# A change to a kernel

A Trainium2 kernel in raw Bass. Each change is traced through the code before it is run; then its result is given, and at the end why.

## The inputs

From the reference program:

~~~python
D_MODEL = 1024
BATCH = 1
SEQ = 512
DEPTH = 1
GRID_W = 64
CTX_LEN = 256
MIX_WIDTH = D_MODEL
HG_WIDTH = MIX_WIDTH // 2
HG_HEADS = 4
HG_KDIM = 128
HG_KEYS = HG_HEADS * HG_KDIM
HG_VDIM = HG_WIDTH // HG_HEADS
SC_WIDTH = MIX_WIDTH - HG_WIDTH
CONV_W = 3
CHUNK = 32
N_EXPERTS = 16
EC_CAPACITY = 2
EXPERT_DFF = 2 * D_MODEL
N_MOD = 6
EPS = 1e-6
IN_COLS = 3 * HG_KEYS + 2 * HG_WIDTH + 3 * SC_WIDTH
D_MIX = D_MODEL
HEAD_DIM = 64
RWKV_HEADS = 6
D_RWKV = RWKV_HEADS * HEAD_DIM
DECAY_LORA = 64
AAA_LORA = 64
GATE_LORA = 128
RWKV_LNX_EPS = 64e-5
MOBA_HEADS = 6
D_MOBA = MOBA_HEADS * HEAD_DIM
MOBA_BLOCK = 256
MOBA_TOPK = 3
MOBA_QCHUNK = 32
GMLP_GROUPS = 4
D_GMLP = GMLP_GROUPS * HEAD_DIM
GMLP_CHUNK = 128
D_FF = ((8 * D_MODEL // 3 + 255) // 256) * 256
NORM_EPS = 1e-6
A_COLS = 3 * D_RWKV + DECAY_LORA + AAA_LORA + GATE_LORA
B_COLS = 3 * D_MOBA
C_COLS = 2 * D_GMLP
D_IN = A_COLS + B_COLS + C_COLS
_first_inputs = second_inputs
_narrow_inputs = second_inputs
def setup_inputs(seed=0):
    out = dict(first_inputs(seed))
    for name, value in second_inputs(seed + 1).items():
        if name != "x":
            out[name + "_2"] = value
    for name, value in third_inputs(seed + 2).items():
        if name != "x":
            out[name + "_3"] = value
    return out
def setup_inputs(seed=0):
    import zlib
    import numpy as np
    out = dict(_drawn_inputs(seed))
    spreads = {}
    factors = {}
    for name, (base, spread) in spreads.items():
        noise = np.random.default_rng([zlib.crc32(name.encode()), seed]).standard_normal(out[name].shape)
        drawn = base * np.exp(spread * noise) if base else spread * noise
        out[name] = jnp.asarray(drawn.astype(out[name].dtype))
    for name, factor in factors.items():
        out[name] = (out[name] * factor).astype(out[name].dtype)
    return out
~~~

## The kernel

This version passes the check below. Parts that the changes do not touch are left out, as marked.

~~~python
from contextlib import ExitStack
import numpy as np
import concourse.bass as bass
from concourse import mybir
F32 = mybir.dt.float32
U32 = mybir.dt.uint32
I32 = mybir.dt.int32
ALU = mybir.AluOpType
ACT = mybir.ActivationFunctionType
AX = mybir.AxisListType
P = 128
D = 1024
T = 512
TC = 256
KD = D // P
# ... lines 16 to 20 left out
EXPERTS = 16
# ... lines 22 to 26 left out
NFF2 = 22
HEADS3 = 8
TAPS3 = 31
NFF3 = 32
INV_LEVELS = 7
WT = 32
RING = 3
EXP_CHUNKS = 3 * D * DFF1 // (P * P * WT)
PRODUCTS = [
# ... lines 36 to 57 left out
CHUNK0, BANK0 = {}, {}
_c = _b = 0
for _name, _f, _k, _banks in PRODUCTS:
    CHUNK0[_name], BANK0[_name] = _c, _b
# ... lines 62 to 65 left out
VECTORS = [
# ... lines 67 to 71 left out
    ("mix_pre3", 8), ("q_norm", 3), ("kv_norm", 2), ("conv3", 248), ("conv_b", 8), ("ln3_g", 8),
    ("ln3_b", 8), ("b_pw2", 8), ("mix_post3", 8), ("mlp_pre3", 8), ("mlp_post3", 8),
]
CONSTANTS = [
# ... lines 76 to 82 stand in the diff
    for name, n in parts:
        out[name] = (at, n)
        at += n
# ... lines 86 to 88 left out
class Semaphores:
# ... lines 90 to 95 left out
    def next(self, reader, name, step=1):
        self.seen[reader, name] = self.seen.get((reader, name), 0) + step
        return self.seen[reader, name]
def three_blocks(nc, x_in, ctx_in, vec_in, const_in, levels_in, pos_in, w_in, out):
    with ExitStack() as stack:
        S = Semaphores(nc, stack)
        sb = lambda name, shape, dt=F32: stack.enter_context(nc.sbuf_tensor(name, shape, dt))
        ring = sb("ring", [P, RING, WT, P])
        X = sb("X", [P, KD, T])
        H = sb("H", [P, KD, T])
        A = sb("A", [P, ARENA, T])
        vec = sb("vec", [P, NV])
        con = sb("con", [P, NC])
        small = sb("small", [P, 512])
        PS = stack.enter_context(nc.psum_tensor("PS", [P, 8, T], F32))
        def vcol(name, j, n=1):
            return vec[:, VOFF[name][0] + j:VOFF[name][0] + j + n]
        def ccol(name, j=0, n=1):
# ... lines 114 to 123 stand in the diff
        SMX = small[:, 192:204].rearrange("p (a t) -> p a t", t=TT)
        AFF = small[:, 256:320].rearrange("p (t e) -> p t e", e=EXPERTS)
        ICOL, GCOL = small[:, 204:212], small[:, 212:220]
        SLOT = small[:, 204:220].rearrange("p (c j) -> p c j", c=2)
        TOPV, TOPI = small[0:16, 320:384], small[0:16, 384:448]
        TOPU = small[:, 448:512].bitcast(U32)[0:16, :]
        def drained(eng, name, f):
            g = BANK0[name] + f
            eng.wait_ge(S[f"drained{g % 4}"], g // 4 + 1)
        def all_drained(eng, name, banks):
            for f in range(max(0, banks - 4), banks):
                drained(eng, name, f)
        def product_ready(eng, name, f):
            g = BANK0[name] + f
            eng.wait_ge(S["product"], g + 1)
            return PS[:, g % 4, :], S[f"drained{g % 4}"]
        def open_bank(name, f):
            g = BANK0[name] + f
            if g >= 4:
                nc.tensor.wait_ge(S[f"drained{g % 4}"], bank_uses(name, f))
            return PS[:, g % 4, :]
        def bank_uses(name, f):
            return (BANK0[name] + f) // 4
        def weight_tile(name, n, wide=1):
            g = CHUNK0[name] + n // WT
            if n % WT == 0:
                nc.tensor.wait_ge(S[f"loaded{g % RING}"], 16 * (g // RING + 1))
            v = ring[:, g % RING, n % WT:n % WT + wide, :]
            return v.rearrange("p a b -> p (a b)") if wide > 1 else v[:, 0, :]
        def products(name, fs, k_tiles, moving, out_width=T, tile0=0):
            begun = False
            for f in fs:
                bank = open_bank(name, f)
                for k in range(k_tiles):
                    n = tile0 + (f - fs[0]) * k_tiles + k
                    mm = nc.tensor.matmul(bank[:, 0:out_width], weight_tile(name, n), moving(k),
                                          start=k == 0, stop=k == k_tiles - 1)
                    begun = begun or n % WT == 0
                    if begun and k < k_tiles - 1:
# ... lines 163 to 177 stand in the diff
                            mm = nc.tensor.matmul(PS[:, b, :], ring[:, g % RING, j * k_tiles + k, :], moving(k),
                                                  start=k == 0, stop=k == k_tiles - 1)
# ... lines 180 to 195 stand in the diff
        def norm_squares(act, src, sq, n):
            for k in range(n):
                nc.scalar.activation(sq(k), src(k), ACT.Square).then_inc(S["squared"], 1)
        def norm_sum(pe, sq, n, bank, stat=None):
            for k in range(n):
                pe.wait_ge(S["squared"], S.next("pe", "squared"))
                mm = nc.tensor.matmul(bank, ones if stat is None else stat, sq(k), start=k == 0, stop=k == n - 1)
            mm.then_inc(S["summed"], 1)
        def norm_power(act, bank, r, width, eps_col=None, scale=None):
            act.wait_ge(S["summed"], S.next("act", "summed"))
            link(act, "act", nc.scalar.activation(r, bank, ACT.Ln, bias=eps if eps_col is None else eps_col,
                                                  scale=1.0 / width))
            nc.scalar.activation(r, r, ACT.Exp, scale=-0.5).then_inc(S["rstd"], 1)
        a = lambda n: A[:, n, :]
        Q, GB, ZF, I1, G1, GC, V1 = 0, 4, 8, 16, 20, 24, 28
        CZ = A[:, 32:38, :].rearrange("p a t -> p (a t)")
# ... lines 212 to 224 left out
        def first_sync(sp):
            sp.dma_start(vec[:, :], vec_in).then_inc(S["inputs"], 16)
            sp.dma_start(con[:, :], const_in).then_inc(S["inputs"], 16)
            sp.dma_start(X[:, :, :], x_in).then_inc(S["inputs"], 16)
            sp.dma_start(CX, ctx_in).then_inc(S["inputs"], 16)
            for g in range(RING):
                sp.dma_start(ring[:, g, :, :], w_in[g].rearrange("p (a b) -> p a b", b=P)).then_inc(S[f"loaded{g}"], 16)
# ... lines 232 to 250 left out
        def first_tensor(pe):
# ... lines 252 to 320 left out
            pe.wait_ge(S["h_ready"], S.next("pe", "h_ready"))
# ... lines 322 to 326 left out
            for k in range(8):
                bank = open_bank("tok1", k)
                for tt in range(TT):
                    mm = nc.tensor.transpose(bank[:, tt * P:(tt + 1) * P], H[:, k, tt * P:(tt + 1) * P], ident)
                    if k == tt == 0:
                        mm.then_inc(S["chunk_used"], 1)
                mm.then_inc(S["product"], 1)
# ... lines 334 to 339 left out
            nc.tensor.transpose(PS[0:CAP, 7, 64:64 + EXPERTS], TOPV, ident[0:EXPERTS, 0:EXPERTS]).then_inc(S["top_t"], 1)
# ... lines 341 to 344 left out
            all_drained(pe, "tok1", 8)
            pe.wait_ge(S["pick"], 1)
            for k in range(8):
                gather_tile(pe, k)
# ... lines 349 to 355 stand in the diff
        KI = (a(45), a(46))
        KE = (a(47), a(48))
        KET = (a(49), a(50))
# ... lines 359 to 556 left out
        YS = A[:, 14:16, :].rearrange("p a t -> p (a t)")
        PUT = A[:, 16, :]
# ... lines 559 to 564 left out
        def gather_tile(pe, k, i=None):
            half = k // 4
            if k % 4 == 0 and i is not None:
                pe.wait_ge(S["comb_out"], i * 8 + (7 + half))
            for tt in range(TT):
                mm = nc.tensor.matmul(PS[:, 2 + half, k % 4 * P:(k % 4 + 1) * P], HTOK[:, tt, k * P:(k + 1) * P],
                                      PICK[:, tt, :], start=tt == 0, stop=tt == TT - 1)
            if k % 4 == 3:
                mm.then_inc(S["gath"], 1)
        def combine_tile(pe, k, i):
            if k == 0:
                pe.wait_ge(S["y_out"], i * 2 + 1)
                pe.wait_ge(S["put"], i + 1)
            if k < 2:
                pe.wait_ge(S["gath_out"], i * 2 + (k + 1))
            else:
                pe.wait_ge(S["comb_out"], i * 8 + (k - 1))
            nc.tensor.matmul(PS[:, 2 + k % 2, :], YS[:, k * P:(k + 1) * P], PUT, start=True, stop=True
                             ).then_inc(S["comb"], 1)
        def expert_chunks(i, n):
            return i * (2 * EXP_CHUNKS) + (CHUNK0["experts"] + 1 + n)
        def experts_tensor(pe):
            pe.sem_inc(S["hid_turned"], 4)
            g0 = CHUNK0["experts"]
            with pe.Fori(0, EXPERTS // 2) as i:
                for b in range(2):
                    at = lambda per, n: i * (2 * per) + (b * per + n)
                    chunk = [12 * b]
                    def arrive():
# ... lines 594 to 601 left out
                        pe.wait_ge(S[f"loaded{g % RING}"], i * (24 // RING * 16) + 16 * (g // RING + 1))
# ... lines 603 to 625 left out
                    for c in range(4):
                        for k in range(8):
# ... lines 628 to 636 left out
                            if k % 4 == 3:
                                mm.then_inc(S["chunk_used"], 1)
# ... lines 639 to 645 left out
        def experts_act(act):
            act.sem_inc(S["silu"], 2)
            act.sem_inc(S["turned_out"], 2)
            with act.Fori(0, EXPERTS // 2) as i:
                for b in range(2):
                    at = lambda per, n: i * (2 * per) + (b * per + n)
                    def turned(c):
                        act.wait_ge(S["hid_turned"], at(4, c + 5))
                        if c == 0:
                            act.wait_ge(S["chunk_used"], expert_chunks(i, EXP_CHUNKS * b))
                        nc.scalar.activation(HT[:, 4 * c:4 * c + 4, :].rearrange("p a b -> p (a b)"),
                                             PS[:, 4 + c % 2, 0:4 * CAP], ACT.Copy).then_inc(S["turned_out"], 1)
                    for c in range(4):
                        act.wait_ge(S["chunk_used"], expert_chunks(i, EXP_CHUNKS * b + 2 * c + 2))
                        act.wait_ge(S["hid"], at(4, c + 1))
                        nc.scalar.activation(SG[c % 2], PS[0:CAP, c % 2, :], ACT.Silu).then_inc(S["silu"], 1)
# ... lines 662 to 664 left out
                act.wait_ge(S["gath"], i * 2 + 4)
                gathered_act(act)
        def gathered_act(act):
            for half in range(2):
                nc.scalar.activation(XS[:, 4 * half:4 * half + 4, :].rearrange("p k s -> p (k s)"), PS[:, 2 + half, :],
                                     ACT.Copy).then_inc(S["gath_out"], 1)
        def combined_dve(dve, k, i):
            dve.wait_ge(S["comb"], i * 8 + (k + 1))
            nc.vector.scalar_tensor_tensor(X[:, k, :], PS[:, 2 + k % 2, :], MOD[:, 40 + k, 0:1], X[:, k, :], ALU.mult, ALU.add
                                           ).then_inc(S["comb_out"], 1)
        def experts_dve(dve):
            dve.sem_inc(S["hid"], 2)
            with dve.Fori(0, EXPERTS // 2) as i:
                for b in range(2):
                    at = lambda per, n: i * (2 * per) + (b * per + n)
# ... lines 680 to 698 left out
                    dve.wait_ge(S["chunk_used"], expert_chunks(i, EXP_CHUNKS * (b + 1)))
# ... lines 700 to 703 left out
        def first_act(act):
            act.wait_ge(S["inputs"], 64)
            nc.scalar.activation(SILU_C.rearrange("p a b -> p (a b)"), vcol("c2", 0, 16), ACT.Silu).then_inc(S["silu_c"], 1)
# ... lines 707 to 712 left out
            nc.scalar.activation(OMLB, LB, ACT.Identity, scale=-1.0, bias=ccol("ones", 0)).then_inc(S["lb"], 1)
            for e, (f, w) in enumerate(WIN1):
                if on_act(f):
                    bank, done = product_ready(act, "win1", e)
                    func = ACT.Copy if f < 4 else ACT.Silu if f >= 16 else ACT.Sigmoid
                    dst = CZ[:, (f - 4) * TC:(f - 3) * TC] if w else a(dest1(f))
                    nc.scalar.activation(dst, bank[:, 0:TC] if w else bank, func).then_inc(done, 1)
                if f == 11 and w:
                    act.wait_ge(S["cgate"], 1)
                    nc.scalar.activation(CL, CF, ACT.Ln).then_inc(S["clog"], 1)
                if f == 3:
                    act.wait_ge(S["crem"], 1)
                    nc.scalar.activation(CF, CF, ACT.Exp).then_inc(S["cexp"], 1)
# ... lines 726 to 731 left out
            for k in range(8):
                drained(act, "wout1", k)
                nc.scalar.activation(H[:, k, :], X[:, k, :], ACT.Square).then_inc(S["squared"], 1)
# ... lines 735 to 738 left out
            for k in range(8):
                bank, done = product_ready(act, "tok1", k)
                nc.scalar.activation(HTOK[:, :, k * P:(k + 1) * P], bank.rearrange("p (a b) -> p a b", b=P), ACT.Copy
                                     ).then_inc(done, 1)
# ... lines 743 to 752 stand in the diff
                u, y, z = a(GC + k), a(GB + k), a(V1 + k)
                link(dve, "dve", nc.vector.tensor_tensor(u, u, z, ALU.mult))
                link(dve, "dve", nc.vector.tensor_scalar(z, u, vcol("conv1", 4 + k), None, ALU.mult))
                link(dve, "dve", nc.vector.scalar_tensor_tensor(grid(z)[:, :, 1:], grid(u)[:, :, :-1], vcol("conv1", k),
# ... lines 757 to 760 left out
        def first_dve(dve):
            dve.wait_ge(S["inputs"], 64)
            nc.vector.tensor_tensor(LBD, vcol("lb", 0, 8), vcol("lb", 8, 8), ALU.subtract).then_inc(S["lb_diff"], 1)
# ... lines 764 to 781 left out
            for dst, src, r, w in ((H, X, RX, 0), (HC, CX, RC, 1)):
                dve.wait_ge(S["rstd"], S.next("dve", "rstd"))
# ... lines 784 to 789 left out
            for e, (f, w) in enumerate(WIN1):
                if not on_act(f):
                    bank, done = product_ready(dve, "win1", e)
                    dst = CZ[:, (f - 4) * TC:(f - 3) * TC] if w else a(dest1(f))
# ... lines 794 to 806 left out
                v = nc.vector.tensor_tensor_scan(c(CF, b), ccol("onerow", 0, TC), c(CL, b), 0.0, ALU.mult, ALU.add)
# ... lines 808 to 825 left out
            for k in range(8):
                bank, done = product_ready(dve, "wout1", k)
# ... lines 828 to 868 left out
            nc.vector.memset(IDX[:, 2 * T:2 * T + 2 * CAP], -1.0)
            nc.vector.memset(PUT, 0.0).then_inc(S["put"], 1)
            nc.vector.memset(YS, 0.0).then_inc(S["y_out"], 1)
            for half in range(2):
# ... lines 873 to 897 stand in the diff
                if k not in waited:
                    pe.wait_ge(S["h_ready"], base + k + 1)
# ... lines 900 to 914 stand in the diff
                    nc.vector.scalar_tensor_tensor(H[:, k, :], H[:, k, :], vcol(gain, k), R2, ALU.mult, ALU.mult
                                                   ).then_inc(S["scaled"], 1)
                if k:
                    dve.wait_ge(S["scaled"], S.next("dve", "scaled"))
                    nc.vector.tensor_tensor(X[:, k - 1, :], X[:, k - 1, :], H[:, k - 1, :], ALU.add
# ... lines 920 to 928 stand in the diff
        def attention_tensor(pe, s, heads, parts, v_tok, rows):
            def score(h, qt):
                n = (qt + 1) * P
# ... lines 932 to 979 left out
        def attention_dve(dve, s, heads, scale):
# ... lines 981 to 986 left out
            for u in range(TT * heads):
# ... lines 988 to 992 left out
                nc.vector.tensor_scalar(ANM[:, u:u + 1], AMX[:, u:u + 1], -scale, None, ALU.mult).then_inc(S[s + "max"], 1)
# ... lines 994 to 999 left out
        GVTOK = A[:, 39:41, :].rearrange("p a t -> p (a t)").rearrange("p (t c) -> p t c", t=TT)
        WS = a(41)
        GSQ = (a(42), a(43))
# ... lines 1003 to 1010 stand in the diff
            mm.then_inc(S["g_mean"], 1)
            norm_sum(pe, lambda k: GSQ[k], 2, PS[:, 5, :])
# ... lines 1013 to 1027 left out
            pe.wait_ge(S["m_vtok"], 3)
            pe.wait_ge(S["g_out"], 2)
            attention_tensor(pe, "m_", HEADS2, moba_parts, lambda h, kt: MVTOK[:, kt, 64 * h:64 * h + 64], half64)
# ... lines 1031 to 1045 stand in the diff
            for j in range(2):
                act.wait_ge(S["g_centre"], j + 1)
                nc.scalar.activation(GSQ[j], a(MG + j), ACT.Square).then_inc(S["squared"], 1)
            norm_power(act, PS[:, 5, :], a(44), 2 * P)
# ... lines 1050 to 1053 left out
            for j in range(3):
                act.wait_ge(S["m_v"], j + 1)
                nc.scalar.activation(MVTOK[:, :, j * P:(j + 1) * P], as_tiles(PS[:, 1 + j, :]), ACT.Copy
# ... lines 1057 to 1073 stand in the diff
                                    ccol("le", 0, P).unsqueeze(1).to_broadcast([P, 4, P]), ALU.mult)
            all_drained(dve, "win2", 24)
            dve.wait_ge(S["g_mean"], 1)
# ... lines 1077 to 1079 left out
            dve.wait_ge(S["rstd"], S.next("dve", "rstd"))
# ... lines 1081 to 1085 left out
            for j in range(2):
                link(dve, "dve", nc.vector.tensor_tensor(as_tiles(GSQ[j]), as_tiles(PS[:, 4 + j, :]),
                                                         vcol("bs", j * P, P).unsqueeze(1).to_broadcast([P, TT, P]), ALU.add))
# ... lines 1089 to 1101 stand in the diff
        C = float(np.exp(-0.5))
        MID, END = P // 2 - 1, P - 1
        SW, LL, KK = (22, 23, 24), (25, 26, 27), (28, 29, 30)
        EX = ((37, 38, 39), (40, 41, 42), (43, 44, 45))
        BI, KX = (46, 47, 48), (KT2, KT2 + 1, KT2 + 2)
# ... lines 1107 to 1117 left out
        def rwkv_tensor(pe):
            pe.wait_ge(S["lora_in"], 2)
            for f in range(6):
                bank = open_bank("lora2", f)
                rows = slice(0, 64) if f < 3 else slice(64, 128)
                nc.tensor.matmul(bank, vec[rows, VOFF["w2a2"][0] + f % 3 * P:VOFF["w2a2"][0] + (f % 3 + 1) * P],
                                 A[rows, LO, :], start=True, stop=True).then_inc(S["product"], 1)
            for p in range(3):
                pe.wait_ge(S["squared"], S.next("pe", "squared"))
# ... lines 1127 to 1224 left out
        def rwkv_act(act):
# ... lines 1226 to 1228 left out
            for f in range(6):
                bank, done = product_ready(act, "lora2", f)
                dst, b = (SW[f], "w0") if f < 3 else (BI[f - 3], "a0")
# ... lines 1232 to 1268 left out
        def rwkv_dve(dve):
# ... lines 1270 to 1309 left out
            for m in range(24):
                dve.wait_ge(S["within"], m + 1)
                src = PS[:, m % 4, :].rearrange("p (q t) -> p q t", q=4)
                dst = SC2[m // 4][:, m % 4, :, :]
# ... lines 1314 to 1365 left out
            for p in range(3):
                y = a(KX[p])
                dve.wait_ge(S["rstd"], S.next("dve", "rstd"))
                link(dve, "dve", nc.vector.scalar_tensor_tensor(y, y, vcol("lnx_g", p), a(34 + p), ALU.mult, ALU.mult))
                link(dve, "dve", nc.vector.scalar_tensor_tensor(y, y, vcol("lnx_b", p), a(37 + p), ALU.add, ALU.add))
            for p in range(3):
                bank, done = product_ready(dve, "gate2", p)
                nc.vector.tensor_tensor(a(RT + p), a(KX[p]), bank, ALU.mult).then_inc(done, 1)
            for p in range(3):
                drained(dve, "gate2", p)
# ... lines 1376 to 1380 left out
        TWO_PI = (6.28125, 8117 / 2.0 ** 22, float(2 * np.pi - 6.28125 - 8117 / 2.0 ** 22))
        ROUND = 1.5 * 2.0 ** 23
        full = lambda h: slice(0, P)
# ... lines 1384 to 1391 stand in the diff
            products("uqkv3", range(12), 3, lambda k: a(CQ + k))
            products("uqkv3", range(12, 20), 2, lambda k: a(CKV + k), tile0=36)
            for f in range(20, 28):
# ... lines 1395 to 1400 left out
                mm.then_inc(S["product"], 1)
            all_drained(pe, "uqkv3", 28)
            for j in range(5):
                src = KROPE if j == 4 else QR + j
                mm = nc.tensor.matmul(PS[:, (4, 5, 6, 7, 0)[j], :], ccol("swap", 0, P), a(src), start=True, stop=True)
                if j == 0:
                    mm.then_inc(S["chunk_used"], 1)
# ... lines 1408 to 1414 left out
            for k in range(8):
                pe.wait_ge(S["conv"], k + 1)
                mm = nc.tensor.matmul(PS[:, 4, :], ones, a(GLU_B + k), start=k == 0, stop=k == 7)
            mm.then_inc(S["conv_mean"], 1)
            norm_sum(pe, lambda k: a(GLU_A + k), 8, PS[:, 5, :])
            pe.wait_ge(S["conv_act"], 8)
# ... lines 1421 to 1435 stand in the diff
                drained(act, "win3a", f)
                nc.scalar.activation(a(24 + f), a(f), ACT.Square).then_inc(S["squared"], 1)
            norm_power(act, PS[:, 5, :], a(30), 3 * P)
# ... lines 1439 to 1442 left out
            for f in range(0, 28):
                if f % 2 == 0:
                    bank, done = product_ready(act, "uqkv3", f)
                    nc.scalar.activation(third_uqkv(f), bank, ACT.Copy).then_inc(done, 1)
            attention_act(act, "l_", HEADS3, 192 ** -0.5, lambda h: a(QN + h), full)
            for k in range(8):
                bank, done = product_ready(act, "wo3", k)
                nc.scalar.activation(a(YA + k), bank, ACT.Copy).then_inc(done, 1)
            for f in range(30):
                bank, done = product_ready(act, "win3b", f)
                dst = a(8 + f) if f < 14 else a(GA3 + f - 14) if f < 22 else a(GC3 + f - 22)
                nc.scalar.activation(dst, bank, ACT.Copy if f < 6 else ACT.Sigmoid).then_inc(done, 1)
            for k in range(8):
                act.wait_ge(S["conv_centre"], k + 1)
                nc.scalar.activation(a(GLU_A + k), a(GLU_B + k), ACT.Square).then_inc(S["squared"], 1)
            norm_power(act, PS[:, 5, :], R2, D)
# ... lines 1459 to 1477 stand in the diff
            for dst, shift in ((SIN, 0.0), (COS, 0.25)):
                link(dve, "dve", nc.vector.tensor_scalar(a(NUM), a(ANG), 1 / (2 * np.pi), shift, ALU.mult, ALU.add))
                link(dve, "dve", nc.vector.tensor_scalar(a(NUM), a(NUM), ROUND, ROUND, ALU.add, ALU.subtract))
# ... lines 1481 to 1484 left out
                nc.vector.tensor_scalar(a(dst), a(dst), -3.1415925, None, ALU.max).then_inc(S["angles"], 1)
            dve.wait_ge(S["rotary"], 1)
            link(dve, "dve", nc.vector.tensor_scalar(a(SIN), a(SIN), ccol("sgn", 0), None, ALU.mult))
            for base, n, r, gain in ((CQ, 3, 30, "q_norm"), (CKV, 2, 31, "kv_norm")):
                dve.wait_ge(S["rstd"], S.next("dve", "rstd"))
# ... lines 1490 to 1492 left out
            for f in range(28):
                if f % 2:
                    bank, done = product_ready(dve, "uqkv3", f)
                    nc.vector.tensor_copy(third_uqkv(f), bank).then_inc(done, 1)
# ... lines 1497 to 1504 left out
            for k0 in range(0, 8, 2):
                for k in (k0, k0 + 1):
                    drained(dve, "win3b", 6 + k)
# ... lines 1508 to 1530 left out
            dve.wait_ge(S["rstd"], S.next("dve", "rstd"))
# ... lines 1532 to 1534 left out
            for k in range(8):
                bank, done = product_ready(dve, "pw3", k)
                nc.vector.scalar_tensor_tensor(a(GC3 + k), bank, vcol("b_pw2", k), a(GC3 + k), ALU.add, ALU.mult
# ... lines 1538 to 1549 stand in the diff
        block = stack.enter_context(nc.Block())
# ... lines 1551 to 1559 stand in the diff
            second_tensor(pe)
            third_tensor(pe)
        @block.scalar
        def _(act):
# ... lines 1564 to 1567 left out
        def _(dve):
# ... lines 1569 to 1572 left out
        def _(pool):
# ... lines 1574 to 1609 left out
    return np.concatenate(out, axis=0)
# ... lines 1611 to 1636 left out
    return np.ascontiguousarray(np.concatenate([col[name] for name, _ in VECTORS], axis=1))
def constants():
# ... lines 1639 to 1649 left out
    c = {
        "ident": f(row == colm), "ones": f(np.ones((P, P))), "ones64": f(row // 64 == colm // 64),
        "le": f(row <= colm), "lt": f(row < colm),
        "blk_le": f((row // 32 == colm // 32) & (row <= colm)),
        "blk_ge": f((row // 32 == colm // 32) & (row >= colm)),
        "future": f(np.where(colm > row, -1e30, 0.0)), "swap": f(swap),
# ... lines 1656 to 1665 stand in the diff
    c = np.concatenate([c[name] for name, _ in CONSTANTS], axis=1)
    return np.ascontiguousarray(c), f(np.concatenate(level + levelt, axis=1))
def kernel(**inputs):
# ... lines 1669 to 1684 left out
~~~

## The check

Each version is built for the chip and then run in the instruction-level simulator with its race detector on. The run must end, and the outputs must be finite and agree with the reference within bounds. A version can fail by a data race, a semaphore race, a deadlock, NaN or inf, wrong values, a read of memory that it has not written, or a refusal by the build. The simulator fills memory that was never written with NaN and refuses most reads of bytes that still belong to an earlier tile.

## Change 1, to the kernel above

~~~diff
--- before.py
+++ after.py
@@ -76,7 +76,7 @@
     ("ident", 128), ("ones", 128), ("ones64", 128), ("le", 128), ("lt", 128), ("future", 128),
     ("swap", 128), ("eps", 4), ("invf", 1), ("sgn", 1),
     ("blk_le", 128), ("blk_ge", 128), ("iota", 512), ("reset", 512), ("tok", 4), ("own16", 16),
-    ("vblk", 4), ("onerow", 512),
+    ("vblk", 4), ("onerow", 512), ("mean", 128),
 ]
 def offsets(parts):
     at, out = 0, {}
@@ -114,10 +114,12 @@
             return con[:, COFF[name][0] + j:COFF[name][0] + j + n]
         ident, ones, ones64 = ccol("ident", 0, P), ccol("ones", 0, P), ccol("ones64", 0, P)
         eps = ccol("eps", 0)
+        mean = ccol("mean", 0, P)
         MOD = small[:, 0:96].rearrange("p (m w) -> p m w", w=2)
         GM = small[:, 96:112].rearrange("p (k w) -> p k w", w=2)
         GF = small[:, 112:120]
         LB, OMLB = small[:, 120:128], small[:, 128:136]
+        GAIN12 = small[:, 136:144]
         SILU_C = small[:, 136:152].rearrange("p (k w) -> p k w", w=2)
         DEC = small[:, 152:184].rearrange("p (b n) -> p b n", n=NCHUNK1)
         LBD = small[:, 184:192]
@@ -163,15 +165,15 @@
                         mm.then_inc(S["chunk_used"], 1)
                         begun = False
                 mm.then_inc(S["product"], 1)
-        def products_loop(name, moving, rounds, k_tiles=8):
+        def products_loop(name, moving, rounds, f0=0, k_tiles=8):
             per = WT // k_tiles
-            assert (RING * per) % 4 == 0 or rounds == 1
+            assert (RING * per) % 4 == 0 and f0 % per == 0
             with nc.tensor.Fori(0, rounds) as i:
                 for s in range(RING):
-                    g = CHUNK0[name] + s
+                    g = CHUNK0[name] + f0 // per + s
                     nc.tensor.wait_ge(S[f"loaded{g % RING}"], i * 16 + 16 * (g // RING + 1))
                     for j in range(per):
-                        f = s * per + j
+                        f = f0 + s * per + j
                         b = (BANK0[name] + f) % 4
                         nc.tensor.wait_ge(S[f"drained{b}"], i * (RING * per // 4) + bank_uses(name, f))
                         for k in range(k_tiles):
@@ -180,16 +182,29 @@
                             if j == k == 0:
                                 mm.then_inc(S["chunk_used"], 1)
                         mm.then_inc(S["product"], 1)
-        def linear(name, moving):
-            _, nf, _, _ = next(p for p in PRODUCTS if p[0] == name)
-            per_round = RING * WT // 8
-            rounds = nf // per_round
+        def first_products(pe, name, raw, sums, norm_at=5):
+            base = S.next("pe", "raw", 8) - 8
+            banks = [open_bank(name, f) for f in range(4)]
+            for k in range(8):
+                pe.wait_ge(S["raw"], base + k + 1)
+                for f in range(4):
+                    mm = nc.tensor.matmul(banks[f], weight_tile(name, 8 * f + k), raw(k), start=k == 0, stop=k == 7)
+                    if k == f == 0:
+                        mm.then_inc(S["chunk_used"], 1)
+                    if k == 7:
+                        mm.then_inc(S["product"], 1)
+                if k == norm_at:
+                    for n, tile in enumerate(sums):
+                        pe.wait_ge(S["sumsq"], S.next("pe", "sumsq"))
+                        nc.tensor.matmul(PS[:, 5 + n, :], mean, tile, start=True, stop=True).then_inc(S["mean"], 1)
+        def other_products(name, moving, nf):
+            rounds = (nf - 4) // (RING * WT // 8)
+            f0 = 4 + rounds * (RING * WT // 8)
             if rounds > 1:
-                products_loop(name, moving, rounds)
-                rest = range(rounds * per_round, nf)
-                products(name, rest, 8, moving, tile0=rounds * per_round * 8)
+                products_loop(name, moving, rounds, f0=4)
+                products(name, range(f0, nf), 8, moving, tile0=8 * f0)
             else:
-                products(name, range(nf), 8, moving)
+                products(name, range(4, nf), 8, moving, tile0=32)
         def link(eng, engine, ins):
             ins.then_inc(S[f"{engine}_step"], 1)
             eng.wait_ge(S[f"{engine}_step"], S.next(engine, f"{engine}_step"))
@@ -349,7 +364,6 @@
             experts_tensor(pe)
             for k in range(8):
                 combine_tile(pe, k, EXPERTS // 2)
-            norm_sum(pe, lambda k: H[:, k, :], 8, PS[:, 5, :])
         TF, LF, PR, CU, RE = a(32), a(33), a(34), a(35), a(36)
         TK = (a(37), a(38))
         QD = (a(41), a(42), a(43), a(44))
@@ -743,10 +757,6 @@
             act.wait_ge(S["gath"], 2)
             gathered_act(act)
             experts_act(act)
-            for k in range(8):
-                act.wait_ge(S["comb_out"], 4 * EXPERTS + k + 1)
-                nc.scalar.activation(H[:, k, :], X[:, k, :], ACT.Square).then_inc(S["squared"], 1)
-            norm_power(act, PS[:, 5, :], a(52), D)
         def convolution_dve(dve):
             grid = lambda t: t.rearrange("p (r w) -> p r w", w=GRID_W)
             for k in range(4):
@@ -873,25 +883,22 @@
                 v = nc.vector.tensor_copy(IDX[:, half * T:(half + 1) * T], PS[:, 4 + half, :])
             link(dve, "dve", v)
             experts_dve(dve)
+            nc.vector.tensor_tensor(GAIN12, vcol("norm_final", 0, 8), vcol("pre_mix", 0, 8), ALU.mult
+                                    ).then_inc(S["gain12"], 1)
             for k in range(8):
                 combined_dve(dve, k, EXPERTS // 2)
             dve.wait_ge(S["comb_out"], 4 * EXPERTS + 8)
-            dve.wait_ge(S["rstd"], S.next("dve", "rstd"))
-            for k in range(8):
-                nc.vector.scalar_tensor_tensor(X[:, k, :], X[:, k, :], vcol("norm_final", k), a(52), ALU.mult, ALU.mult
-                                               ).then_inc(S["x_new"], 1)
         DUMMYC = small[:, 252:253]
         R2 = a(52)
         LEVELS = con[:, COFF["blk_le"][0]:COFF["blk_le"][0] + 2 * INV_LEVELS * P]
         level = lambda n, turned: LEVELS[:, (turned * INV_LEVELS + n) * P:(turned * INV_LEVELS + n + 1) * P]
         as_tiles = lambda v: v.rearrange("p (a b) -> p a b", b=P)
-        def pre_norm_act(act):
+        def pre_norm_act(act, gain, raw):
             for k in range(8):
                 act.wait_ge(S["x_new"], S.next("act", "x_new"))
-                nc.scalar.activation(H[:, k, :], X[:, k, :], ACT.Square).then_inc(S["squared"], 1)
-            norm_power(act, PS[:, 5, :], R2, D)
-        def pre_norm_tensor(pe):
-            norm_sum(pe, lambda k: H[:, k, :], 8, PS[:, 5, :])
+                nc.scalar.activation(raw(k), X[:, k, :], ACT.Identity, scale=vcol(gain, k)).then_inc(S["raw"], 1)
+                nc.scalar.activation(H[:, k, :], X[:, k, :], ACT.Square).then_inc(S["xsq"], 1)
+            power_act(act)
         def normed_input(pe):
             base, waited = S.next("pe", "h_ready", 8) - 8, set()
             def tile(k):
@@ -900,15 +907,44 @@
                     waited.add(k)
                 return H[:, k, :]
             return tile
-        def pre_norm_dve(dve, gain):
+        def square_sum_dve(dve, sq, each):
+            base = S.next("dve", "xsq", 8 * each) - 8 * each
+            add = lambda to, of: nc.vector.tensor_tensor(sq(to), sq(to), sq(of), ALU.add)
+            for k in range(0, 8, 2):
+                dve.wait_ge(S["xsq"], base + each * (k + 2))
+                v = add(k, k + 1)
+            link(dve, "dve", v)
+            add(0, 2)
+            link(dve, "dve", add(4, 6))
+            add(0, 4).then_inc(S["sumsq"], 1)
+        def power_act(act):
+            nc.scalar.preload_act_table(ACT.Ln)
+            act.wait_ge(S["mean"], S.next("act", "mean"))
+            link(act, "act", nc.scalar.activation(R2, PS[:, 5, :], ACT.Ln, bias=eps))
+            nc.scalar.activation(R2, R2, ACT.Exp, scale=-0.5).then_inc(S["rstd"], 1)
+        def pre_norm_dve(dve, raw):
+            square_sum_dve(dve, lambda k: H[:, k, :], 1)
             dve.wait_ge(S["rstd"], S.next("dve", "rstd"))
             for k in range(8):
-                nc.vector.scalar_tensor_tensor(H[:, k, :], X[:, k, :], vcol(gain, k), R2, ALU.mult, ALU.mult
-                                               ).then_inc(S["h_ready"], 1)
-        def post_norm_dve(dve, name, gain):
+                nc.vector.tensor_tensor(H[:, k, :], raw(k), R2, ALU.mult).then_inc(S["h_ready"], 1)
+        def first_out_dve(dve, name, f, dst):
+            bank, done = product_ready(dve, name, f)
+            return nc.vector.tensor_tensor(dst, bank, R2, ALU.mult).then_inc(done, 1)
+        def post_norm_tensor(pe, sq):
+            pe.wait_ge(S["msum"], S.next("pe", "msum"))
+            nc.tensor.matmul(PS[:, 5, :], mean, sq(0), start=True, stop=False)
+            pe.wait_ge(S["msq"], S.next("pe", "msq", 8))
+            nc.tensor.matmul(PS[:, 5, :], mean, sq(7), start=False, stop=True).then_inc(S["mean"], 1)
+        def post_norm_dve(dve, name, gain, sq):
             for k in range(8):
                 bank, done = product_ready(dve, name, k)
+                dve.wait_ge(S["msq"], S.next("dve", "msq"))
                 nc.vector.tensor_copy(H[:, k, :], bank).then_inc(done, 1)
+                if 0 < k < 6:
+                    link(dve, "dve", nc.vector.tensor_tensor(sq(0), sq(0), sq(k), ALU.add))
+                elif k == 6:
+                    nc.vector.tensor_tensor(sq(0), sq(0), sq(k), ALU.add).then_inc(S["msum"], 1)
+            drained(dve, name, 7)
             dve.wait_ge(S["rstd"], S.next("dve", "rstd"))
             for k in range(9):
                 if k < 8:
@@ -920,9 +956,50 @@
                                             ).then_inc(S["x_new"], 1)
         def post_norm_act(act, name, sq):
             for k in range(8):
-                drained(act, name, k)
-                nc.scalar.activation(sq(k), H[:, k, :], ACT.Square).then_inc(S["squared"], 1)
-            norm_power(act, PS[:, 5, :], R2, D)
+                bank, _ = product_ready(act, name, k)
+                nc.scalar.activation(sq(k), bank, ACT.Square).then_inc(S["msq"], 1)
+            power_act(act)
+        def block1_norms_act(act):
+            act.wait_ge(S["gain12"], 1)
+            for k in range(8):
+                act.wait_ge(S["comb_out"], 4 * EXPERTS + k + 1)
+                nc.scalar.activation(RAW(k), X[:, k, :], ACT.Identity, scale=GAIN12[:, k:k + 1]).then_inc(S["raw"], 1)
+                nc.scalar.activation(H[:, k, :], X[:, k, :], ACT.Square).then_inc(S["xsq"], 1)
+                nc.scalar.activation(a(32 + k), X[:, k, :], ACT.Square, scale=vcol("norm_final", k)).then_inc(S["xsq"], 1)
+            S.next("act", "x_new", 8)
+            nc.scalar.preload_act_table(ACT.Ln)
+            act.wait_ge(S["mean"], S.next("act", "mean", 2))
+            nc.scalar.activation(R2, PS[:, 6, :], ACT.Ln, bias=ccol("eps", 3))
+            link(act, "act", nc.scalar.activation(a(50), PS[:, 5, :], ACT.Ln, bias=eps))
+            nc.scalar.activation(R2, R2, ACT.Exp, scale=-0.5).then_inc(S["rstd"], 1)
+            nc.scalar.activation(a(50), a(50), ACT.Exp, scale=-0.5).then_inc(S["rstd"], 1)
+        def block1_norms_dve(dve):
+            base = S.next("dve", "xsq", 16) - 16
+            add = lambda t: nc.vector.tensor_tensor(t[0], t[0], t[1], ALU.add)
+            one, two = lambda j, k: (H[:, j, :], H[:, k, :]), lambda j, k: (a(32 + j), a(32 + k))
+            for k in range(0, 8, 2):
+                dve.wait_ge(S["xsq"], base + 2 * k + 4)
+                add(one(k, k + 1))
+                v = add(two(k, k + 1))
+            link(dve, "dve", v)
+            add(one(0, 2))
+            add(two(0, 2))
+            add(one(4, 6))
+            link(dve, "dve", add(two(4, 6)))
+            link(dve, "dve", add(two(0, 4)))
+            add(one(0, 4)).then_inc(S["sumsq"], 1)
+            dve.wait_ge(S["sumsq"], S.next("dve", "sumsq"))
+            nc.vector.scalar_tensor_tensor(a(32), H[:, 0, :], eps, a(32), ALU.mult, ALU.add).then_inc(S["sumsq"], 1)
+            dve.wait_ge(S["rstd"], S.next("dve", "rstd"))
+            for k in range(8):
+                nc.vector.tensor_tensor(H[:, k, :], RAW(k), R2, ALU.mult).then_inc(S["h_ready"], 1)
+        def block1_out_dve(dve):
+            dve.wait_ge(S["rstd"], S.next("dve", "rstd"))
+            for k in range(8):
+                nc.vector.scalar_tensor_tensor(X[:, k, :], X[:, k, :], vcol("norm_final", k), a(50), ALU.mult, ALU.mult
+                                               ).then_inc(S["x_new"], 1)
+        RAW = lambda k: a(24 + k)
+        RAW3 = lambda k: a(32 + k)
         PROB = A[:, 24:28, :]
         PT_ = (A[:, 28:32, :], A[:, 32:36, :])
         AMX, ANM, ASUM, AREC = (small[:, 256 + 32 * j:288 + 32 * j] for j in range(4))
@@ -1003,8 +1080,8 @@
         MIX2 = [RT, RT + 1, RT + 2, MQ, MQ + 1, MQ + 2, MU, MU + 1]
         moba_parts = lambda h: [(A[half64(h), MQ + h // 2, :], A[half64(h), MK + h // 2, :])]
         def second_tensor(pe):
-            pre_norm_tensor(pe)
-            linear("win2", normed_input(pe))
+            first_products(pe, "win2", RAW, (H[:, 0, :], a(32)))
+            other_products("win2", normed_input(pe), 24)
             all_drained(pe, "win2", 24)
             for j in range(2):
                 mm = nc.tensor.matmul(PS[:, 4, :], ones, a(MG + j), start=j == 0, stop=j == 1)
@@ -1031,15 +1108,15 @@
             rwkv_tensor(pe)
             pe.wait_ge(S["mixed2"], PAIRS2)
             products("wout2", range(8), 8, lambda k: a(MIX2[k]))
-            norm_sum(pe, lambda k: a(24 + k), 8, PS[:, 5, :])
-            pre_norm_tensor(pe)
-            linear("ffin2", normed_input(pe))
+            post_norm_tensor(pe, RAW)
+            first_products(pe, "ffin2", RAW, (H[:, 0, :],))
+            other_products("ffin2", normed_input(pe), 2 * NFF2)
             all_drained(pe, "ffin2", 2 * NFF2)
             products("ffout2", range(8), NFF2, lambda k: a(k))
-            norm_sum(pe, lambda k: a(24 + k), 8, PS[:, 5, :])
+            post_norm_tensor(pe, RAW)
         def second_act(act):
-            pre_norm_act(act)
-            for f in range(24):
+            block1_norms_act(act)
+            for f in range(4, 24):
                 if f >= 20 or f % 2:
                     bank, done = product_ready(act, "win2", f)
                     nc.scalar.activation(a(f), bank, ACT.Gelu_apprx_tanh if f >= 20 else ACT.Copy).then_inc(done, 1)
@@ -1057,17 +1134,25 @@
                                      ).then_inc(S["m_vtok"], 1)
             attention_act(act, "m_", HEADS2, 64 ** -0.5, lambda h: A[half64(h), MQ + h // 2, :], half64)
             rwkv_act(act)
-            post_norm_act(act, "wout2", lambda k: a(24 + k))
-            pre_norm_act(act)
-            for j in range(NFF2):
+            post_norm_act(act, "wout2", RAW)
+            pre_norm_act(act, "pre_ffn", RAW)
+            for j in range(2):
+                drained(act, "ffin2", 2 * j)
+                nc.scalar.activation(a(22 + j), a(22 + j), ACT.Silu).then_inc(S["gate_early"], 1)
+            for j in range(2, NFF2):
                 bank, done = product_ready(act, "ffin2", 2 * j)
-                if j >= 2:
+                if j < 4:
+                    act.wait_ge(S["hid_early"], j - 1)
+                else:
                     drained(act, "ffin2", 2 * j - 3)
                 nc.scalar.activation(a(22 + j % 2), bank, ACT.Silu).then_inc(done, 1)
-            post_norm_act(act, "ffout2", lambda k: a(24 + k))
+            post_norm_act(act, "ffout2", RAW)
         def second_dve(dve):
-            pre_norm_dve(dve, "pre_mix")
-            for f in range(0, 20, 2):
+            block1_norms_dve(dve)
+            for f in range(4):
+                first_out_dve(dve, "win2", f, a(f))
+            block1_out_dve(dve)
+            for f in range(4, 20, 2):
                 bank, done = product_ready(dve, "win2", f)
                 nc.vector.tensor_copy(a(f), bank).then_inc(done, 1)
             nc.vector.tensor_tensor(as_tiles(WS), as_tiles(vcol("ws", 0, 512)),
@@ -1089,13 +1174,20 @@
                 nc.vector.tensor_tensor(a(MU + j), a(MU + j), GSQ[j], ALU.mult).then_inc(S["g_out"], 1)
             attention_dve(dve, "m_", HEADS2, 64 ** -0.5)
             rwkv_dve(dve)
-            post_norm_dve(dve, "wout2", "post_mix")
-            pre_norm_dve(dve, "pre_ffn")
-            for j in range(NFF2):
+            post_norm_dve(dve, "wout2", "post_mix", RAW)
+            pre_norm_dve(dve, RAW)
+            for j in range(2):
+                first_out_dve(dve, "ffin2", 2 * j, a(22 + j))
+                first_out_dve(dve, "ffin2", 2 * j + 1, a(j))
+            drained(dve, "ffin2", 3)
+            for j in range(2):
+                dve.wait_ge(S["gate_early"], j + 1)
+                nc.vector.tensor_tensor(a(j), a(j), a(22 + j), ALU.mult).then_inc(S["hid_early"], 1)
+            for j in range(2, NFF2):
                 bank, done = product_ready(dve, "ffin2", 2 * j + 1)
                 drained(dve, "ffin2", 2 * j)
                 nc.vector.tensor_tensor(a(j), a(22 + j % 2), bank, ALU.mult).then_inc(done, 1)
-            post_norm_dve(dve, "ffout2", "post_ffn")
+            post_norm_dve(dve, "ffout2", "post_ffn", RAW)
         def second_pool(pool):
             pool.wait_ge(S["x_new"], 8)
             pool.dma_start(LEVELS, levels_in).then_inc(S["levels"], 16)
@@ -1384,8 +1476,8 @@
         mla_parts = lambda h: [(a(QN + h), a(KN + h)),
                                (A[half64(h), QR + h // 2, :], A[half64(h), KROPE, :])]
         def third_tensor(pe):
-            pre_norm_tensor(pe)
-            products("win3a", range(8), 8, normed_input(pe))
+            first_products(pe, "win3a", RAW, (H[:, 0, :],))
+            other_products("win3a", normed_input(pe), 8)
             norm_sum(pe, lambda k: a(24 + k), 3, PS[:, 5, :])
             norm_sum(pe, lambda k: a(27 + k), 2, PS[:, 6, :])
             pe.wait_ge(S["low_rank"], 1)
@@ -1421,15 +1513,15 @@
             products("pw3", range(8), 8, lambda k: a(GLU_B + k))
             pe.wait_ge(S["merged"], 8)
             products("wout3", range(8), 8, lambda k: a(GC3 + k))
-            norm_sum(pe, lambda k: a(24 + k), 8, PS[:, 5, :])
-            pre_norm_tensor(pe)
-            linear("ff1_3", normed_input(pe))
+            post_norm_tensor(pe, RAW)
+            first_products(pe, "ff1_3", RAW3, (H[:, 0, :],))
+            other_products("ff1_3", normed_input(pe), NFF3)
             pe.wait_ge(S["hidden3"], NFF3)
             products("ff2_3", range(8), NFF3, lambda k: a(k))
-            norm_sum(pe, lambda k: a(32 + k), 8, PS[:, 5, :])
+            post_norm_tensor(pe, RAW3)
         def third_act(act):
-            pre_norm_act(act)
-            for f in range(8):
+            pre_norm_act(act, "mix_pre3", RAW)
+            for f in range(4, 8):
                 bank, done = product_ready(act, "win3a", f)
                 nc.scalar.activation(a(f), bank, ACT.Copy).then_inc(done, 1)
             for f in range(5):
@@ -1459,19 +1551,21 @@
             for k in range(8):
                 act.wait_ge(S["conv_norm"], k + 1)
                 nc.scalar.activation(a(GLU_B + k), a(GLU_B + k), ACT.Silu, bias=vcol("ln3_b", k)).then_inc(S["conv_act"], 1)
-            post_norm_act(act, "wout3", lambda k: a(24 + k))
-            pre_norm_act(act)
-            for f in range(NFF3):
+            post_norm_act(act, "wout3", RAW)
+            pre_norm_act(act, "mlp_pre3", RAW3)
+            for f in range(4, NFF3):
                 bank, done = product_ready(act, "ff1_3", f)
                 nc.scalar.activation(a(f), bank, ACT.Relu).then_inc(done, 1)
-            post_norm_act(act, "ff2_3", lambda k: a(32 + k))
+            post_norm_act(act, "ff2_3", RAW3)
         def third_uqkv(f):
             if f < 20:
                 return a(QN + f if f < 8 else QR + f - 8 if f < 12 else KN + f - 12)
             half, tt = (f - 20) // TT, (f - 20) % TT
             return VTOK3[:, tt, half * T:(half + 1) * T]
         def third_dve(dve):
-            pre_norm_dve(dve, "mix_pre3")
+            pre_norm_dve(dve, RAW)
+            for f in range(4):
+                first_out_dve(dve, "win3a", f, a(f))
             dve.wait_ge(S["positions"], 16)
             link(dve, "dve", nc.vector.tensor_copy(a(ANG), a(COS).bitcast(I32)))
             link(dve, "dve", nc.vector.tensor_scalar(a(ANG), a(ANG), ccol("invf", 0), None, ALU.mult))
@@ -1538,12 +1632,15 @@
                                                ).then_inc(done, 1)
                 drained(dve, "pw3", k)
                 nc.vector.tensor_tensor(a(GC3 + k), a(GC3 + k), a(GA3 + k), ALU.add).then_inc(S["merged"], 1)
-            post_norm_dve(dve, "wout3", "mix_post3")
-            pre_norm_dve(dve, "mlp_pre3")
+            post_norm_dve(dve, "wout3", "mix_post3", RAW)
+            pre_norm_dve(dve, RAW3)
+            for f in range(4):
+                bank, done = product_ready(dve, "ff1_3", f)
+                nc.vector.scalar_tensor_tensor(a(f), bank, 0.0, R2, ALU.max, ALU.mult).then_inc(done, 1)
             for f in range(NFF3):
                 drained(dve, "ff1_3", f)
                 nc.vector.tensor_tensor(a(f), a(f), a(f), ALU.mult).then_inc(S["hidden3"], 1)
-            post_norm_dve(dve, "ff2_3", "mlp_post3")
+            post_norm_dve(dve, "ff2_3", "mlp_post3", RAW3)
         def third_pool(pool):
             pool.wait_ge(S["x_new"], 24)
             pool.dma_start(a(COS).bitcast(I32), pos_in.partition_broadcast(P)).then_inc(S["positions"], 16)
@@ -1551,9 +1648,10 @@
         @block.sync
         def _(sp):
             first_sync(sp)
-            sp.wait_ge(S["x_new"], 40)
-            sp.dma_start(out, X[:, :, :]).then_inc(S["stored"], 16)
-            sp.wait_ge(S["stored"], 16)
+            for j in range(4):
+                sp.wait_ge(S["x_new"], 32 + 2 * j + 2)
+                sp.dma_start(out[:, 2 * j:2 * j + 2, :], X[:, 2 * j:2 * j + 2, :]).then_inc(S["stored"], 16)
+            sp.wait_ge(S["stored"], 64)
         @block.tensor
         def _(pe):
             first_tensor(pe)
@@ -1656,10 +1754,10 @@
         "iota": f(np.arange(T)[None]), "reset": f((np.arange(T) % CHUNK1 != 0)[None]),
         "tok": f(row + P * np.arange(4)[None]), "own16": f(row == np.arange(16)[None]),
         "vblk": f(row // 32 == np.arange(4)[None]),
-        "eps": f(np.array([[1e-6, 64e-5, 20 * np.log(2) / 2, 0.0]])),
+        "eps": f(np.array([[1e-6, 64e-5, 20 * np.log(2) / 2, 1e-12]])),
         "invf": (10000.0 ** (-(2 * j.astype(np.float32)) / 64)).astype(np.float32)[:, None],
         "sgn": np.where(r % 64 < 32, -1.0, 1.0).astype(np.float32)[:, None],
-        "onerow": f(np.ones((1, T))),
+        "onerow": f(np.ones((1, T))), "mean": f(np.full((P, P), 1.0 / D)),
     }
     for name, n in CONSTANTS:
         assert c[name].shape == (P, n), name
~~~

### Trace

1. The hunks in order.
   - CONSTANTS and the constants table gain `("mean", 128)`, and eps column 3 becomes 1e-12.
   - `GAIN12` is placed in small[136:144].
   - `products_loop` takes f0. `linear` gives way to `first_products` (four banks open at once, semaphores raw, sumsq, mean) and `other_products`.
   - `first_tensor` loses the `norm_sum` after `combine_tile`. `first_act` loses its squares and power. `first_dve` loses the final scaling and gains GAIN12.
   - Pre and post norms are rewritten with xsq, sumsq, mean, msq, msum, banks 5 and 6, RAW a(24..31) and RAW3 a(32..39).
   - `block1_norms_*` and `block1_out_dve` are new and use a(32..39), a(50) and a(52).
   - The second and third blocks call these. The first four outputs are drained by DVE with R2.
   - The output store is cut in four.

2. Does the levels load overwrite `mean`? LEVELS covers 2 * 7 * 128 = 1792 columns from blk_le. The constants from blk_le to onerow take 128 + 128 + 512 + 512 + 4 + 16 + 4 + 512 = 1816. `mean` starts at 1816, past the load. It arrives with con, behind `inputs`. Closed.

3. GAIN12 shares small[136:144] with SILU_C. It is written after `experts_dve`, long after the modulation product that SILU_C feeds. ACT waits on gain12 before reading it. The modulation lines are left out, so no more is claimed.

4. Chunks and banks of `first_products`: weight index 8 * f + k runs over 0..31, one chunk of WT = 32. Only n = 0 waits on loaded, and it is met first. `chunk_used` rises once and `product` four times, in f order at k = 7. For win2, rounds = 20 // 12 = 1, so range(4, 24) runs with tile0=32. For ffin2, rounds = 40 // 12 = 3 and f0 = 40; the loop starts at chunk CHUNK0 + 1, and the rest is four features at tile 320. For ff1_3, rounds = 28 // 12 = 2, f0 = 28. The counts agree.

5. Can the sum matmul at k = 5 deadlock? PE waits on sumsq, DVE on xsq for all eight tiles, and ACT needs only x_new or comb_out for those. ACT then waits on mean. No edge leads back to PE. Closed.

6. The block 1 formula: r1 = (m1 + eps)^-1/2, and the product of both norms is (m2 + eps * m1 + eps^2)^-1/2. DVE forms `H[:, 0, :] * eps + a(32)`, and ACT uses bias 1e-12 on bank 6. RAW carries both gains. PE reads H[0] and a(32) after sumsq 1 and 2. The values are right.

7. Which accesses to banks 2 and 3 surround the new early start? The tail of `first_tensor` runs `combine_tile(pe, k, 8)`, writing `PS[:, 2 + k % 2, :]`. For k = 7 it waits on comb_out >= 64 + 6 = 70. `combined_dve(k)` reads the same bank after comb >= 64 + k + 1, then raises comb_out to 64 + k + 1. So comb_out 70 means DVE has finished k = 5. Its reads for k = 6 (bank 2, comb_out 71) and k = 7 (bank 3, comb_out 72) may still be ahead.

8. What does PE do next? `first_products(pe, "win2", RAW, ...)` calls `open_bank` for f = 0..3. Four consecutive g cover g % 4 = 0, 1, 2, 3, so banks 2 and 3 are among them. `open_bank` waits on drained{b} only. `combined_dve` increments comb_out and no drained semaphore, so that wait says nothing about DVE's combine reads.

9. Does the raw wait cover it? At k = 0 PE waits on `base + 1`, one raw increment. ACT issues that after `act.wait_ge(S["comb_out"], 4 * EXPERTS + 1)`, which is 65. Only DVE's k = 0 is implied, and PE already had 70. The inner loop over f then issues `start=True` matmuls to all four banks at k = 0. Raw 7 and 8, which would imply comb_out 71 and 72, are waited on only at k = 6 and 7, after these writes.

10. Could the weight wait order it? `loaded` is raised by ring DMAs, which recycle slots by `chunk_used` from PE; the streaming lines are left out. No printed line ties them to comb_out 72, and all printed combine consumers use comb_out alone. The removed code had the ordering: `norm_sum` took eight squared increments, the last behind comb_out 72, before PE moved on. That wait went with the block.

11. So a PE write of bank 3 (win2 f = 3, k = 0) and the DVE read `PS[:, 3, :]` of combine 7 are unordered, and likewise bank 2 with combine 6. Combine 7 finishes on PE just as DVE may start reading it, and PE goes on with no wait tied to that read. The Trainium skill's PSUM page asks for a semaphore guard by bank and quadrant between TensorE writes and VectorE reads; here the bytes are also the same. An actual overlap depends on timing, but the missing order does not.

12. Post norms: ACT squares from the product's bank, and DVE waits on msq before its copy raises drained, so the bank has one reader at a time. msum rises at k = 6 with tiles 0..6 summed, and PE adds tile 7 by its second matmul after msq has risen eight times. Closed.

13. The early ffin2 tiles: DVE fills a(22), a(0), a(23), a(1), and ACT applies Silu after drained. ACT's j = 2 waits on hid_early 1 before writing a(22), and j = 3 waits on 2. Closed.

14. RAW is rewritten by ACT only after x_new, behind rstd and so behind PE's reads of the squares. RAW3 at 32..39 stays clear of the ff1_3 outputs 0..31. Closed.

15. The store waits on 34, 36, 38, 40 of x_new. Five groups of eight make 40. Closed.

16. Weighing: arithmetic, counts and waits hold elsewhere. The one fault is the start of win2 in banks 2 and 3 while DVE's last two combine reads are ordered by comb_out 71 and 72, which PE never waits on before writing. The order is absent on every schedule, and this is met before any output. The forecast is a data race in PSUM.

Verdict before the run: it fails with a data race (chance of passing: 7 in 100).

### Result

The version failed with a data race.

~~~text
PsumBankConflict: PSUM bank conflict (core 0): DVE READ(PS) and the earlier PE WRITE(PS) both use PSUM bank 2, partitions 0-31, and nothing orders them: the earlier instruction is PE instruction #3231 and engine DVE is only synchronized with PE instructions through #3227.
Prior Instruction I-1931 :  PE Matmult out=[dt.float32@PS_set+1024:[[4096, 128], [1, 512]]] in=[dt.float32@A_set+12288:[[27136, 128], [1, 512]], dt.float32@ring_set+6144:[[12288, 128], [1, 128]]] start_tensor_calc=True stop_tensor_calc=False tile_size=(128, 128) tile_position=(0, 0) 
Current Instruction I-7829 : DVE TensorScalarPtr wait:S[comb]>=71 out=[dt.float32@X_set+3072:[[4096, 128], [1, 512]]] in=[dt.float32@PS_set+1024:[[4096, 128], [1, 512]], dt.float32@small_set+92:[[512, 128], [1, 1]], dt.float32@X_set+3072:[[4096, 128], [1, 512]]] op0=AluOpType.mult reverse0=False op1=AluOpType.add reverse1=False apply_transpose=False is_tensor_scalar_addr=False is_scalar_tensor_tensor=True is_tensor_tensor_scan=False negate_second_output=False  update:S[comb_out]++1
~~~

## Trying a fix

Steps 7 to 11 found this. `PS_set+1024` is bank 2, `X_set+3072` is X tile 6, and `S[comb]>=71` marks combine 6. `A_set+12288` is RAW(0) and `ring_set+6144` is weight tile 16 of its slot, so PE #3231 is win2 f = 2, k = 0. PE needs comb_out 72 first.

~~~diff
--- before.py
+++ after.py
@@ -1081,4 +1081,5 @@
         moba_parts = lambda h: [(A[half64(h), MQ + h // 2, :], A[half64(h), MK + h // 2, :])]
         def second_tensor(pe):
+            pe.wait_ge(S["comb_out"], 4 * EXPERTS + 8)
             first_products(pe, "win2", RAW, (H[:, 0, :], a(32)))
             other_products("win2", normed_input(pe), 24)
~~~

The loop raises comb_out to 64 and the last eight combines raise it to 72, so the wait puts all DVE reads of banks 2 and 3 before win2 writes them. PE has issued every combine by then and DVE needs nothing later, so no deadlock follows. Other first_products calls reuse banks whose last readers raise drained. The remaining risk is a second fault hidden behind this one, in arena tiles 24 to 39 whose earlier uses are partly left out, or in the new norms. Chance of passing: 83 in 100.

The patched version passed the check.

The run confirms that waiting for `comb_out` 72 closes the race and that no later fault appears in the simulator; the patched version was not run on a chip. It cures the fault, with slightly more order than needed: the k = 0 matmuls of f = 0 and 1 wait too, and their overlap with combines 6 and 7 is given up. The wait could stand just before f = 2 for this call.

## Why change 1 failed

The rule, from the message and the Trainium skill's PSUM page, is to order two engines by bank and quadrant. Before the change, `norm_sum` made PE take eight `squared`, the last behind `comb_out` 72, so the removed reduction also protected the banks. On a chip, an overlap gives `PSUM_COLLISION` and wrong reads, and an early PE write replaces the unread product.

The trace in hindsight. Steps 7 to 9 decided it, and the patched version settles the rest of the simulator check. Step 14 is false: "RAW is rewritten by ACT only after x_new". `post_norm_act` writes it after `product_ready`, and `block1_norms_act` after `comb_out` 65 to 72; only `pre_norm_act` waits on `x_new`. Step 3 (modulation) and step 10 (weight streaming) rested on left-out lines; the message settles step 10, since no order reached DVE's read. Step 5 says that ACT needs only `x_new` or `comb_out`; `block1_norms_act` also waits on `gain12`, which DVE raises before its last combines, so the conclusion of no deadlock holds.

To carry over. When a change removes a step between two phases, its waits go with it. For each PSUM bank and quadrant that the next phase uses, check that the remaining waits order that use after the previous phase's last accesses by other engines, especially reads signalled by a semaphore that the bank opener does not wait on.
